# A change to a kernel

A Trainium2 kernel in raw Bass. Each change is traced through the code before it is run; then its result is given, and at the end why.

## The inputs

From the reference program:

~~~python
D_MODEL = 1024
BATCH = 1
SEQ = 2048
DEPTH = 1
MIX_WIDTH = D_MODEL
ATT_WIDTH = MIX_WIDTH // 2
CONV_WIDTH = MIX_WIDTH - ATT_WIDTH
ATT_HEADS = 4
ATT_DH = ATT_WIDTH // (2 * ATT_HEADS)
ATT_VH = 2 * ATT_DH
CONV_GROUPS = 8
CONV_K = 3
D_FF = ((8 * D_MODEL // 3 + 255) // 256) * 256
N_BUCKETS = 32
MAX_DISTANCE = 128
Q_BLOCK = 128
EPS = 1e-6
IN_WIDTH = 3 * ATT_WIDTH + 3 * CONV_WIDTH
kernel_name = 'hybrid_diffattn_shortconv_encoder'
_drawn_inputs = setup_inputs
def setup_inputs(seed: int = 0) -> dict:
    key = jax.random.key(seed)
    ks = jax.random.split(key, 20)
    f32 = jnp.float32
    nrm = lambda k, shape, scale: jax.random.normal(k, shape, f32) * scale
    return {
        'x': jax.random.normal(ks[0], (BATCH, SEQ, D_MODEL), f32),
        'norm_mix_g': 1.0 + nrm(ks[1], (DEPTH, D_MODEL), 0.02),
        'w_in': nrm(ks[2], (DEPTH, D_MODEL, IN_WIDTH), D_MODEL ** -0.5),
        'lambda_q1': nrm(ks[3], (DEPTH, ATT_DH), 0.1),
        'lambda_k1': nrm(ks[4], (DEPTH, ATT_DH), 0.1),
        'lambda_q2': nrm(ks[5], (DEPTH, ATT_DH), 0.1),
        'lambda_k2': nrm(ks[6], (DEPTH, ATT_DH), 0.1),
        'subln_g': 1.0 + nrm(ks[7], (DEPTH, ATT_VH), 0.02),
        'rel_bias': nrm(ks[8], (N_BUCKETS, ATT_HEADS), 0.5),
        'conv_w': nrm(ks[9], (DEPTH, CONV_K, CONV_WIDTH), CONV_K ** -0.5),
        'w_out': nrm(ks[10], (DEPTH, MIX_WIDTH, D_MODEL), MIX_WIDTH ** -0.5),
        'norm_ffn_g': 1.0 + nrm(ks[11], (DEPTH, D_MODEL), 0.02),
        'w_gate': nrm(ks[12], (DEPTH, D_MODEL, D_FF), D_MODEL ** -0.5),
        'w_up': nrm(ks[13], (DEPTH, D_MODEL, D_FF), D_MODEL ** -0.5),
        'w_down': nrm(ks[14], (DEPTH, D_FF, D_MODEL), D_FF ** -0.5),
        'final_g': 1.0 + nrm(ks[15], (D_MODEL,), 0.02),
    }
def setup_inputs(seed=0):
    import zlib
    import numpy as np
    out = dict(_drawn_inputs(seed))
    spreads = {}
    factors = {'lambda_q1': 4.691,
     'lambda_k1': 3.414,
     'lambda_q2': 8.0,
     'subln_g': 5.848,
     'norm_ffn_g': 4.87,
     'final_g': 2.859}
    for name, (base, spread) in spreads.items():
        noise = np.random.default_rng([zlib.crc32(name.encode()), seed]).standard_normal(out[name].shape)
        drawn = base * np.exp(spread * noise) if base else spread * noise
        out[name] = __import__('jax').numpy.asarray(drawn.astype(out[name].dtype))
    for name, factor in factors.items():
        out[name] = (out[name] * factor).astype(out[name].dtype)
    return out
~~~

## The kernel

This version passes the check below. Parts that the changes do not touch are left out, as marked.

~~~python
from contextlib import ExitStack
import concourse.bass as bass
from concourse import mybir
from concourse.alu_op_type import AluOpType as ALU
FP32 = mybir.dt.float32
F32R = mybir.dt.float32r
ACT = mybir.ActivationFunctionType
AXIS = mybir.AxisListType
P = 128
BANK = 512
SEQ, D = 2048, 1024
HEADS, DH = 4, 64
D_FF = 2816
EPS = 1e-6
LAM_INIT = 0.2
KT = D // P
# ... lines 17 to 21 left out
F_CHUNKS = D_FF // P
# ... lines 23 to 27 left out
def build(nc, x, norm_mix_g, w_in, lambda_q1, lambda_k1, lambda_q2, lambda_k2, subln_g, rel_bias, conv_w,
# ... lines 29 to 36 left out
    with ExitStack() as kept:
        def sem(name):
            return kept.enter_context(nc.semaphore(name))
        def keep(name, shape, dt=FP32):
            return kept.enter_context(nc.sbuf_tensor(name, shape, dt))
        identity = keep("identity", [P, P])
# ... lines 43 to 68 left out
        projected = front.enter_context(nc.psum_tensor("projected", [P, 4 * BANK], FP32))
        u_turned = front.enter_context(nc.psum_tensor("u_turned", [P, 2, KT, P], FP32))
# ... lines 71 to 118 left out
        scores = mid.enter_context(nc.psum_tensor("scores", [P, 2, HALF], FP32))
        tile_turned = mid.enter_context(nc.psum_tensor("tile_turned", [P, 2, 4, P], FP32))
        o_sum = mid.enter_context(nc.psum_tensor("o_sum", [P, BANK], FP32))
        o_norm = mid.enter_context(nc.psum_tensor("o_norm", [P, BANK], FP32))
# ... lines 123 to 173 left out
        def at(offset, name, shape, dt=FP32):
            return nc.alloc_sbuf_tensor_at(name, shape, dt, offset=origin + offset)
        SLOT = 16384
        tail = 7 * SLOT
        z_slot = [[at(SLOT * k + 8192 * n, f"z_{'hi' if n == 0 else 'lo'}_{k}", [P, 4, BANK], F32R) for n in range(2)] for k in range(7)]
        o_part = [at(3 * SLOT + 32768 * n, f"o_part_{'hi' if n == 0 else 'lo'}", [P, KT, D], F32R) for n in range(2)]
        o_raw = at(0, "o_raw", [P, KT, D])
        m_part = [at(tail + 8192 * n, f"m_part_{'hi' if n == 0 else 'lo'}", [P, 2, KT, P], F32R) for n in range(2)]
# ... lines 182 to 203 stand in the diff
        out_gain = at(4 * SLOT, "out_gain", [P, D])
        sink = at(5 * SLOT, "sink", [P, 4, D])
        row_sumsq = at(tail + 94208, "row_sumsq", [P, 16])
        row_mean = at(tail + 94272, "row_mean", [P, 16])
        row_rstd = at(tail + 94336, "row_rstd", [P, 16])
        y_sumsq = at(tail + 94400, "y_sumsq", [P, 16])
        y_mean = at(tail + 94464, "y_mean", [P, 16])
        y_rstd = at(tail + 94528, "y_rstd", [P, 16])
        banks = back_psum.enter_context(nc.psum_tensor("banks", [P, 8, BANK], FP32))
        back_psum.close()
        o_sums = [banks[:, 2 * n:2 * n + 2].rearrange("p b n -> p (b n)") for n in range(2)]
        z_turned = [banks[:, 4 + 2 * n:6 + 2 * n].rearrange("p b (k q) -> p (b k) q", q=P) for n in range(2)]
        c_bank = [banks[:, b] for b in (0, 1, 4, 5)]
        BANK_OF = (0, 1, 0, 2, 3, 2, 3)
        y_banks = [banks[:, b:b + 2].rearrange("p b n -> p (b n)") for b in (2, 6, 0, 4)]
        rows_dram = nc.dram_tensor("rows_x", (SEQ, D), FP32, kind="Internal").ap()
        z_dram = nc.dram_tensor("z_blocks", (2, 7, 4, P, BANK), FP32, kind="Internal").ap()
        hid_dram = nc.dram_tensor("hidden_t", (F_CHUNKS, P, SEQ), FP32, kind="Internal").ap()
        ORDER = [8 * half + i + 4 * b for half in range(2) for i in range(4) for b in range(2)]
        N_ROWS = len(ORDER)
        STEPS = 2 * F_CHUNKS
        mid_done = sem("mid_done")
        o_loaded = [sem(f"o_loaded_{i}") for i in range(KT)]
        m_loaded = [sem(f"m_loaded_{i}") for i in range(2)]
        rows_loaded = [sem(f"rows_loaded_{i}") for i in range(2)]
        rows_stored = [sem(f"rows_stored_{i}") for i in range(2)]
        ffn_gain_loaded, out_gain_loaded = sem("ffn_gain_loaded"), sem("out_gain_loaded")
        o_hi_ready, o_lo_ready, m_hi_ready, m_lo_ready = map(sem, ("o_hi_ready", "o_lo_ready", "m_hi_ready", "m_lo_ready"))
        o_summed, rows_added, row_sumsq_ready, row_mean_ready, row_rstd_ready = map(
            sem, ("o_summed", "rows_added", "row_sumsq_ready", "row_mean_ready", "row_rstd_ready"))
        z_ready, z_turned_ready, zt_ready, zt_sum_ready = map(sem, ("z_ready", "z_turned_ready", "zt_ready", "zt_sum_ready"))
# ... lines 235 to 241 stand in the diff
        hid_loaded = [sem(f"hid_loaded_{i}") for i in range(2)]
        down_loaded = [sem(f"down_loaded_{i}") for i in range(2)]
        y_rows_loaded = [sem(f"y_rows_loaded_{i}") for i in range(8)]
        f_hi_ready, f_lo_ready, y_ready, y_added = map(sem, ("f_hi_ready", "f_lo_ready", "y_ready", "y_added"))
        y_sumsq_ready, y_mean_ready, y_rstd_ready, out_ready = map(sem, ("y_sumsq_ready", "y_mean_ready", "y_rstd_ready", "out_ready"))
# ... lines 247 to 250 left out
        def _(sp):
# ... lines 252 to 254 left out
            def load_x(sb, j):
                sp.wait_ge(u_ready, 4 * sb + j + 1)
                rows = x_rows[sb * BANK + j * P:sb * BANK + (j + 1) * P, :] if isinstance(sb, int) else x_rows[bass.ds(sb * BANK + j * P, P), :]
# ... lines 258 to 326 left out
            def load_q(h, b):
                sp.wait_ge(q_ready, 4 * h + b + 1)
                for half in range(2):
                    src = qkv_dram[bass.ds(h + b // 4, 1), :, (b % 4) * BANK:(b % 4 + 1) * BANK]
                    sp.dma_start(q_stage[half * DH:(half + 1) * DH], src.rearrange("o (c r) s -> r (o c) s", c=2)).then_inc(q_loaded, 16)
            def load_k(h, j):
                sp.wait_ge(k_ready, 4 * h + j + 1)
                for half in range(2):
                    src = qkv_dram[bass.ds(h + HEADS, 1), :, j * BANK:(j + 1) * BANK]
# ... lines 336 to 382 left out
            def load_rows(n):
                i = ORDER[n]
                if n >= 2:
                    sp.wait_ge(rows_stored[n % 2], 16 * (n // 2))
                    sp.wait_ge(z_ready, n - 1)
                sp.dma_start(rows[:, n % 2], x_rows[i * P:(i + 1) * P, :]).then_inc(rows_loaded[n % 2], 16)
            def store_rows(n):
                i = ORDER[n]
                sp.wait_ge(rows_added, n + 1)
                sp.dma_start(rows_dram[i * P:(i + 1) * P, :], rows[:, n % 2]).then_inc(rows_stored[n % 2], 16)
            def store_z(pair):
                half, column = pair // 4, pair % 4 * P
                sp.wait_ge(zt_ready, 2 * pair + 2)
                for k, src in ((0, zt[:, 0, 0:4]), (2, zt[:, 0, 4:8]), (6, zt[:, 1, 4:8])):
                    sp.dma_start(z_dram[half, k, :, :, column:column + P].rearrange("k p t -> p k t"), src).then_inc(z_stored[half], 16)
                for n, k in ((0, 4), (1, 1), (2, 3), (3, 5)):
                    sp.wait_ge(zt_sum_ready, 4 * pair + n + 1)
                    sp.dma_start(z_dram[half, k, :, :, column:column + P].rearrange("k p t -> p k t"), zt_sum[:, n]).then_inc(z_stored[half], 16)
            load_m(0)
            sp.dma_start(o_raw[:, 0], w_out[0, 0:P, :]).then_inc(o_loaded[0], 16)
            load_m(1)
            for kt in range(1, KT):
                sp.dma_start(o_raw[:, kt], w_out[0, kt * P:(kt + 1) * P, :]).then_inc(o_loaded[kt], 16)
# ... lines 406 to 424 stand in the diff
                if n in (10, 11, 12, 13):
                    if n == 10:
                        sp.wait_ge(z_stored[0], 16 * 28)
                    else:
                        sp.wait_ge(z_lo_ready, n - 10)
                    sp.dma_start(z_stage[0][:, :, :], z_dram[0, n - 10].rearrange("k p t -> p k t")).then_inc(z_loaded[0], 16)
            def store_hid(half, step, chunk, b):
# ... lines 432 to 472 stand in the diff
                    if group >= 2:
                        sp.wait_ge(out_stored[slot], 16)
                    sp.dma_start(y_rows[:, slot], rows_dram[i * P:(i + 1) * P, :]).then_inc(y_rows_loaded[slot], 16)
            def load_down(group, chunk, slot, wait=True):
                if wait:
                    sp.wait_ge(f_lo_ready, 2 * (F_CHUNKS * group + chunk) - 2)
                sp.dma_start(hid_raw[:, slot], hid_dram[bass.ds(chunk, 1), :, group * BANK:(group + 1) * BANK].rearrange("o p t -> p (o t)")
                             ).then_inc(hid_loaded[slot], 16)
# ... lines 481 to 486 stand in the diff
            store_hid(1, STEPS - 1, F_CHUNKS - 1, 1)
            sp.wait_ge(product_ready, 7 * STEPS)
            load_y_rows(0)
            sp.dma_start(out_gain[:, :], final_g[0:1, :].to_broadcast([P, D])).then_inc(out_gain_loaded, 16)
            with sp.Fori(1, F_CHUNKS // 2) as pair:
                load_down(0, 2 * pair, 0)
                load_down(0, 2 * pair + 1, 1)
            for group in range(1, 4):
                if group == 2:
                    sp.wait_ge(hid_stored[0], 16 + 16 * STEPS)
# ... lines 497 to 506 left out
        def _(pool):
# ... lines 508 to 531 left out
            with pool.Fori(0, HEADS - 1) as h:
                for t in LATER:
                    attention_step(h, t)
            for t in LATER:
                attention_step(HEADS - 1, t)
            pool.sem_inc(mid_done, 1)
# ... lines 538 to 574 stand in the diff
                    pool.wait_ge(y_mean_ready, n + 1)
                    nc.gpsimd.tensor_tensor(y_rstd[:, n:n + 1], y_mean[:, n:n + 1], neg_half[:, 0:1], ALU.pow).then_inc(y_rstd_ready, 1)
                for j in range(4):
                    n = 4 * group + j
# ... lines 579 to 581 left out
        def _(act):
# ... lines 583 to 588 left out
            def square(sb, j):
                act.wait_ge(x_loaded[j % 2], 32 * sb + 16 * (j // 2) + 16)
                nc.scalar.activation(conv_y[:, (j % 2) * D:(j % 2 + 1) * D], x_tile[:, j % 2], ACT.Square,
                                     accum_out=sumsq[:, j:j + 1]).then_inc(sumsq_ready, 1)
# ... lines 593 to 676 left out
            def exponential(h, t, part):
                rows = exp_0[:, t % 4] if part == 0 else exp_1[:, t % 2]
                act.wait_ge(neg_max_ready, 32 * h + 2 * t + part + 1)
                nc.scalar.activation(rows, rows, ACT.Exp, bias=neg_max[:, t % 2, part:part + 1],
                                     accum_out=exp_sum[:, part, t % 16:t % 16 + 1]).then_inc(exp_ready, 1)
# ... lines 682 to 741 left out
            def split_m(n):
                act.wait_ge(m_loaded[n % 2], 32 * (n // 2) + 32)
                if n >= 2:
                    act.wait_ge(o_summed, n - 1)
                nc.scalar.activation(m_part[0][:, n % 2], m_raw[:, n % 2], ACT.Copy).then_inc(m_hi_ready, 1)
            def split_o(kt):
                act.wait_ge(o_loaded[kt], 16)
# ... lines 749 to 757 stand in the diff
                if pair and n % 2 == 0:
                    act.wait_ge(z_stored[(pair - 1) // 4], 16 * 7 * ((pair - 1) % 4 + 1))
                nc.scalar.activation(zt[:, n % 2], z_turned[n % 2], ACT.Copy).then_inc(zt_ready, 1)
            def split_z(half, k, stage, loads):
                act.wait_ge(z_loaded[stage], 16 * loads)
# ... lines 763 to 774 stand in the diff
            def copy_p_0(step):
                act.wait_ge(product_ready, 7 * step + 1)
                nc.scalar.activation(p_0[:, :], c_bank[0], ACT.Copy).then_inc(p_0_ready, 1)
            def silu_first(step):
                act.wait_ge(product_ready, 7 * step + 3)
                act.wait_ge(hid_ready, 2 * step - 1 + 2)
                nc.scalar.activation(silu_0[:, :], c_bank[0], ACT.Silu).then_inc(silu_0_ready, 1)
# ... lines 782 to 793 stand in the diff
            split_m(0)
            for kt in range(KT):
                split_o(kt)
            split_m(1)
            for n in range(N_ROWS):
                square_rows(n)
                if n + 2 < N_ROWS:
# ... lines 801 to 831 stand in the diff
                if parts_used:
                    act.wait_ge(y_ready, 4 * n - 4)
                nc.scalar.activation(hid_part[slot][0][:, :], hid_raw[:, slot], ACT.Copy).then_inc(f_hi_ready, 1)
                act.wait_ge(down_loaded[slot], 8 * F_CHUNKS * group + 8 * (chunk - slot) + 16)
                nc.scalar.activation(down_part[slot][0][:, :], down_raw[:, slot], ACT.Copy).then_inc(f_hi_ready, 1)
            def square_y(group, j):
                n = 4 * group + j
                act.wait_ge(y_added, n + 1)
                nc.scalar.activation(sink[:, j], y_rows[:, n % 8], ACT.Square, accum_out=y_sumsq[:, n:n + 1]).then_inc(y_sumsq_ready, 1)
# ... lines 841 to 858 left out
        def _(dve):
# ... lines 860 to 992 left out
            def attention_step(h, t):
# ... lines 994 to 1000 left out
                for what in DVE_ORDER[t % 4].split():
# ... lines 1002 to 1007 left out
                    if what == "r" and exists(h, t, -1):
                        tb, slot = (t - 1) % 16, (t - 1) % 2
# ... lines 1010 to 1054 left out
            def split_o(kt):
                dve.wait_ge(o_hi_ready, kt + 1)
                nc.vector.tensor_tensor(o_part[1][:, kt], o_raw[:, kt], o_part[0][:, kt].bitcast(FP32),
                                        ALU.subtract).then_inc(o_lo_ready, 1)
            def add_rows(n):
                dve.wait_ge(o_summed, n + 1)
                dve.wait_ge(rows_loaded[n % 2], 16 * (n // 2) + 16)
                nc.vector.tensor_tensor(rows[:, n % 2], o_sums[n % 2], rows[:, n % 2], ALU.add).then_inc(rows_added, 1)
            def norm_rows(n):
# ... lines 1064 to 1077 stand in the diff
                dve.wait_ge(product_ready, 7 * step + product + 1)
                dve.wait_ge(combined, 5 * step + after + 5)
                nc.vector.tensor_tensor(out_tile[:, :], c_bank[bank], addend[:, :], ALU.add).then_inc(combined, 1)
            def make_u_2(step):
                dve.wait_ge(hid_ready, 2 + 2 * step)
                dve.wait_ge(p_0_ready, step + 1)
                combine(step, u_2, 1, 1, p_0, 0)
            def make_u_3(step):
                combine(step, u_3, 3, 2, u_2, U2)
            def make_c_22(step):
                combine(step, up_1, 4, 3, u_3, U3)
            def make_c_21(step):
                combine(step, up_0, 5, 2, u_2, U2)
            def make_c_12(step):
                combine(step, u_2, 6, 3, u_2, U2)
            def hidden(step, b):
                if b == 0:
                    dve.wait_ge(silu_0_ready, step + 1)
                    dve.wait_ge(combined, 5 * step + C21 + 5)
                else:
# ... lines 1098 to 1104 stand in the diff
                    if k == 3:
                        make_u_3(step)
                    if k == 4:
                        make_c_22(step)
                    if k == 5:
                        make_c_21(step)
# ... lines 1111 to 1120 stand in the diff
                split_o(kt)
            split_m(1)
            for n in range(N_ROWS):
                add_rows(n)
                if n + 2 < N_ROWS:
                    split_m(n + 2)
# ... lines 1127 to 1164 stand in the diff
                nc.vector.tensor_tensor(hid_part[slot][1][:, :], hid_raw[:, slot], hid_part[slot][0][:, :].bitcast(FP32),
                                        ALU.subtract).then_inc(f_lo_ready, 1)
                dve.wait_ge(f_hi_ready, 2 * n + 2)
                nc.vector.tensor_tensor(down_part[slot][1][:, :], down_raw[:, slot], down_part[slot][0][:, :].bitcast(FP32),
                                        ALU.subtract).then_inc(f_lo_ready, 1)
            def add_y(group, j):
                n = 4 * group + j
                dve.wait_ge(y_ready, 4 * F_CHUNKS * group + 4 * (F_CHUNKS - 1) + j + 1)
                dve.wait_ge(y_rows_loaded[n % 8], 16 * (group // 2) + 16)
                nc.vector.tensor_tensor(y_rows[:, n % 8], y_banks[j], y_rows[:, n % 8], ALU.add).then_inc(y_added, 1)
            def mean_y(group, j):
                n = 4 * group + j
                dve.wait_ge(y_sumsq_ready, n + 1)
                nc.vector.tensor_scalar(y_mean[:, n:n + 1], y_sumsq[:, n:n + 1], 1.0 / D, EPS, ALU.mult, ALU.add).then_inc(y_mean_ready, 1)
            def norm_y(group, j):
                n = 4 * group + j
# ... lines 1181 to 1187 stand in the diff
            for group in range(4):
                for chunk in range(2, 6):
                    split_down(group, chunk, chunk % 2)
                    if group:
                        mean_y(group - 1, chunk - 2)
                        norm_y(group - 1, chunk - 2)
                with dve.Fori(3, F_CHUNKS // 2) as pair:
                    split_down(group, 2 * pair, 0)
                    split_down(group, 2 * pair + 1, 1)
# ... lines 1197 to 1206 left out
        def _(pe):
# ... lines 1208 to 1213 left out
            def product(bank, r, rows):
                for kt in range(KT):
                    for n, (w, u) in enumerate(((0, 0), (0, 1), (1, 0))):
                        last = nc.tensor.matmul(projected[:, bank * BANK:(bank + 1) * BANK], w_part[w][:, r, kt],
# ... lines 1218 to 1220 left out
            def turn_u(sb, j):
                pe.wait_ge(u_ready, 2 + 4 * sb + j + 1)
                pe.wait_ge(u_lo_ready, 4 * sb + j + 1)
                for kt in range(KT):
                    last = nc.tensor.transpose(u_turned[:, j % 2, kt], u_tile[:, j % 2, kt * P:(kt + 1) * P],
# ... lines 1226 to 1284 left out
            def value_part(h, t, e):
                for kt in range(2 * e, 2 * e + 2):
                    for n, (v, a) in enumerate(((0, 0), (0, 1), (1, 0))):
                        last = nc.tensor.matmul(o_sum[:, :], v_part[v][:, kt], a_t[a][:, kt],
# ... lines 1289 to 1299 left out
            def attention_step(h, t):
                groups = len(step_groups(h, t))
                for what in PE_ORDER[t % 4].split():
# ... lines 1303 to 1313 left out
                    if what == "M" and exists(h, t, -8):
                        pe.wait_ge(o_sq_ready, 4 * h + t // 4 - 1)
                        for j in range(4):
                            last = nc.tensor.matmul(o_norm[:, j:j + 1], o_sq[:, j * P:(j + 1) * P], mean_col[:, :], start=True, stop=True)
                        last.then_inc(o_mean_ready, 1)
                    if what == "R" and exists(h, t, -10):
                        pe.wait_ge(head_rstd_ready, 4 * h + t // 4 - 1)
                        for j in range(4):
                            last = nc.tensor.matmul(o_norm[:, j * P:(j + 1) * P], head_rstd[:, j:j + 1].to_broadcast([P, P]), identity[:, :],
# ... lines 1323 to 1338 left out
            def project_tile(n):
# ... lines 1340 to 1342 left out
                for kt in range(KT):
                    if n == 0:
                        pe.wait_ge(o_lo_ready, kt + 1)
                    for t, (m, w) in enumerate(((0, 0), (0, 1), (1, 0))):
                        for b in range(2):
                            last = nc.tensor.matmul(o_sums[n % 2][:, b * BANK:(b + 1) * BANK], m_part[m][:, n % 2, kt],
                                                    o_part[w][:, kt, b * BANK:(b + 1) * BANK], start=(kt == 0 and t == 0),
                                                    stop=(kt == KT - 1 and t == 2))
                last.then_inc(o_summed, 1)
            def turn_z(n):
                pe.wait_ge(z_ready, n + 1)
# ... lines 1354 to 1360 stand in the diff
                if fresh is not None:
                    pe.wait_ge(z_lo_ready, 7 * fresh + k + 1)
                if k == 0:
                    pe.wait_ge(silu_0_ready, step)
# ... lines 1365 to 1376 left out
                for kt in range(4):
                    for t, (w, z) in enumerate(((0, 0), (0, 1), (1, 0))):
                        last = nc.tensor.matmul(c_bank[BANK_OF[k]], w_slot[k][w][:, kt], z_slot[k][z][:, kt],
# ... lines 1380 to 1382 left out
            def first_product(k):
# ... lines 1384 to 1391 left out
                for kt in range(4):
                    for t, (w, z) in enumerate(((0, 0), (0, 1), (1, 0))):
                        last = nc.tensor.matmul(c_bank[BANK_OF[k]], w_slot[k][w][:, kt], z_slot[k][z][:, kt],
                                                start=(kt == 0 and t == 0 and k in (0, 1, 3, 4)), stop=(kt == 3 and t == 2),
                                                skip_group_check=True)
                last.then_inc(product_ready, 1)
            for n in range(N_ROWS):
# ... lines 1399 to 1410 stand in the diff
                for k in range(7):
                    block_product(step, k)
            for k in range(7):
                block_product(F_CHUNKS, k, 1)
            with pe.Fori(F_CHUNKS + 1, STEPS) as step:
                for k in range(7):
                    block_product(step, k)
            def down_chunk(group, chunk, slot, fresh=False, final=False):
                n = F_CHUNKS * group + chunk
                pe.wait_ge(f_lo_ready, 2 * n + 2)
                for j in range(4):
# ... lines 1422 to 1425 left out
                    for t, (h, w) in enumerate(((0, 0), (0, 1), (1, 0))):
                        for c in range(2):
                            last = nc.tensor.matmul(y_banks[j][:, c * BANK:(c + 1) * BANK], hid_part[slot][h][:, j * P:(j + 1) * P],
# ... lines 1429 to 1465 left out
~~~

## The check

Each version is built for the chip and then run in the instruction-level simulator with its race detector on. The run must end, and the outputs must be finite and agree with the reference within bounds. A version can fail by a data race, a semaphore race, a deadlock, NaN or inf, wrong values, a read of memory that it has not written, or a refusal by the build. The simulator fills memory that was never written with NaN and refuses most reads of bytes that still belong to an earlier tile. The race detector takes semaphore waits and drains, with what follows from them, as order. Queue order serves between TensorE's matmuls and transposes, except in the row-tile case below; on another engine it does not order a compute instruction's write after an earlier compute instruction's read, whatever the distance. It also counts as data races, when nothing orders them, two engines on one PSUM bank and 32-partition quadrant, reads included; two matmuls from different row tiles of one tiling mode into one bank and quadrant; and two Pool instructions in which different Q7 cores both read or both write the same 16 partitions, the cores being counted from each operand's start partition. A wait on an engine's compute instruction covers its earlier compute instructions. Most reads of SBUF or PSUM bytes last written under another tensor's name are refused, padding included.

## Change 1, to the kernel above

~~~diff
--- before.py
+++ after.py
@@ -182,22 +182,24 @@
         m_raw = at(tail + 16384, "m_raw", [P, 2, KT, P])
         ffn_gain = at(tail + 24576, "ffn_gain", [P, D])
         rows = at(tail + 28672, "rows", [P, 2, D])
-        z_tile = at(tail + 36864, "z_tile", [P, 2, D])
-        zt = at(tail + 45056, "zt", [P, 2, KT, P])
-        zt_sum = at(tail + 53248, "zt_sum", [P, 4, 4, P])
-        w_slot = [[at(tail + 4096 * k + 2048 * n, f"w_{'hi' if n == 0 else 'lo'}_{k}", [P, 4, P], F32R) for n in range(2)] for k in range(7)]
-        z_stage = [at(tail + 77824, "z_stage_0", [P, 4, BANK]), at(tail + 28672, "z_stage_1", [P, 4, BANK])]
+        z_tile = at(tail + 36864, "z_tile", [P, D])
+        zt = at(tail + 40960, "zt", [P, 2, KT, P])
+        zt_sum = at(tail + 49152, "zt_sum", [P, 4, 4, P])
+        w_at = [81920 + 4096 * k for k in range(3)] + [4096 * k for k in range(4)]
+        w_slot = [[at(tail + w_at[k] + 2048 * n, f"w_{'hi' if n == 0 else 'lo'}_{k}", [P, 4, P], F32R) for n in range(2)] for k in range(7)]
+        z_stage = [at(tail + 73728, "z_stage_0", [P, 4, BANK]), at(tail + 28672, "z_stage_1", [P, 4, BANK])]
+        p_0 = at(tail + 16384, "p_0", [P, BANK])
+        u_2 = at(tail + 18432, "u_2", [P, BANK])
+        u_3 = at(tail + 20480, "u_3", [P, BANK])
+        up_1 = at(tail + 22528, "up_1", [P, BANK])
+        up_0 = at(tail + 40960, "up_0", [P, BANK])
+        silu_0 = at(tail + 43008, "silu_0", [P, BANK])
         hid_stage = at(tail + 45056, "hid_stage", [P, 2, BANK])
-        u_3 = at(tail + 36864, "u_3", [P, BANK])
-        up_0 = at(tail + 38912, "up_0", [P, BANK])
-        up_1 = at(tail + 40960, "up_1", [P, BANK])
-        silu_0 = at(tail + 43008, "silu_0", [P, BANK])
-        gu_raw = at(tail + 61440, "gate_up_raw", [P, 2, KT, P])
-        w_sum = at(tail + 69632, "w_sum", [P, 4, 4, P])
-        p_0 = at(tail + 86016, "p_0", [P, BANK])
-        u_2 = at(tail + 88064, "u_2", [P, BANK])
-        down_raw = at(tail + 53248, "down_raw", [P, 2, D])
-        hid_raw = at(tail + 90112, "hid_raw", [P, 2, BANK])
+        g_raw = [at(tail + 57344, "gate_raw_0", [P, KT, P]), at(tail + 24576, "gate_raw_1", [P, KT, P])]
+        up_raw = [at(tail + 61440, "up_raw_0", [P, KT, P]), at(tail + 36864, "up_raw_1", [P, KT, P])]
+        w_sum = at(tail + 65536, "w_sum", [P, 4, 4, P])
+        down_raw = at(tail + 49152, "down_raw", [P, 2, D])
+        hid_raw = at(tail + 28672, "hid_raw", [P, 2, BANK])
         hid_part = [[at(SLOT * s + 2048 * n, f"hid_{'hi' if n == 0 else 'lo'}_{s}", [P, BANK], F32R) for n in range(2)] for s in range(2)]
         down_part = [[at(SLOT * s + 4096 + 4096 * n, f"down_{'hi' if n == 0 else 'lo'}_{s}", [P, D], F32R) for n in range(2)] for s in range(2)]
         y_rows = at(2 * SLOT, "y_rows", [P, 8, D])
@@ -235,7 +237,9 @@
         z_stored = [sem(f"z_stored_{i}") for i in range(2)]
         z_loaded = [sem(f"z_loaded_{i}") for i in range(2)]
         z_hi_ready, z_lo_ready = sem("z_hi_ready"), sem("z_lo_ready")
-        gu_loaded, w_sum_ready, w_hi_ready_2, w_lo_ready_2 = map(sem, ("gate_up_loaded", "w_sum_ready", "gate_up_hi_ready", "gate_up_lo_ready"))
+        z_placed = [sem(f"z_placed_{k}") for k in (4, 5, 6)]
+        gu_loaded = [sem(f"gate_up_loaded_{i}") for i in range(2)]
+        w_sum_ready, w_hi_ready_2, w_lo_ready_2 = map(sem, ("w_sum_ready", "gate_up_hi_ready", "gate_up_lo_ready"))
         product_ready, p_0_ready, combined, silu_0_ready, silu_1_ready, hid_ready = map(
             sem, ("product_ready", "p_0_ready", "combined", "silu_0_ready", "silu_1_ready", "hid_ready"))
         hid_stored = [sem(f"hid_stored_{i}") for i in range(2)]
@@ -406,19 +410,21 @@
             load_rows(0)
             load_rows(1)
             sp.dma_start(ffn_gain[:, :], norm_ffn_g[0:1, :].to_broadcast([P, D])).then_inc(ffn_gain_loaded, 16)
-            def load_gate_up(step, chunk):
-                sp.wait_ge(w_lo_ready_2, 7 * step)
-                for n, w in enumerate((w_gate, w_up)):
-                    sp.dma_start(gu_raw[:, n], w[0].rearrange("(kt p) n -> p kt n", p=P)[:, :, bass.ds(chunk * P, P)]
-                                 ).then_inc(gu_loaded, 16)
+            def load_gate_up(chunk, slot):
+                for raw, w in ((g_raw, w_gate), (up_raw, w_up)):
+                    sp.dma_start(raw[slot][:, :, :], w[0].rearrange("(kt p) n -> p kt n", p=P)[:, :, bass.ds(chunk * P, P)]
+                                 ).then_inc(gu_loaded[slot], 16)
             for n in range(N_ROWS):
                 if n + 2 < N_ROWS:
                     load_m(n + 2)
                 if n == 2:
-                    for g, w in enumerate((w_gate, w_up)):
-                        sp.dma_start(gu_raw[:, g], w[0].rearrange("(kt p) n -> p kt n", p=P)[:, :, 0:P]).then_inc(gu_loaded, 16)
+                    load_gate_up(0, 0)
                 if n % 2 == 0 and n >= 2:
                     store_z(n // 2 - 1)
+                if n == N_ROWS - 1:
+                    sp.wait_ge(o_summed, N_ROWS)
+                    for k in (4, 5, 6):
+                        sp.dma_start(z_slot[k][1][:, :, :].bitcast(FP32), z_dram[0, k].rearrange("k p t -> p k t")).then_inc(z_placed[k - 4], 16)
                 store_rows(n)
                 if n + 2 < N_ROWS:
                     load_rows(n + 2)
@@ -432,41 +438,41 @@
                 sp.wait_ge(hid_ready, 2 + 2 * step + b + 1)
                 sp.dma_start(hid_dram[bass.ds(chunk, 1), :, half * HALF + b * BANK:half * HALF + (b + 1) * BANK].rearrange("o p t -> p (o t)"),
                              hid_stage[:, b]).then_inc(hid_stored[b], 16)
-            def load_z_late(k):
-                sp.wait_ge(z_lo_ready, k - 1)
-                if k == 4:
-                    sp.wait_ge(z_ready, N_ROWS)
-                    sp.wait_ge(rows_stored[0], 16 * (N_ROWS // 2))
-                    sp.wait_ge(rows_stored[1], 16 * (N_ROWS // 2))
-                sp.dma_start(z_stage[(k + 1) % 2][:, :, :], z_dram[0, k].rearrange("k p t -> p k t")).then_inc(z_loaded[(k + 1) % 2], 16)
             def load_z_next(k):
                 sp.wait_ge(z_lo_ready, 7 + k - 1)
                 sp.wait_ge(z_stored[1], 16 * 28)
+                sp.wait_ge(rows_stored[k % 2], 16 * (N_ROWS // 2))
                 sp.dma_start(z_stage[k % 2][:, :, :], z_dram[1, k].rearrange("k p t -> p k t")).then_inc(z_loaded[k % 2], 16)
-            load_z_late(4)
+            def gate_up_step(half, step, chunk, slot, next_chunk=None):
+                if next_chunk is not None:
+                    sp.wait_ge(w_lo_ready_2, 7 * step + 7)
+                    load_gate_up(next_chunk, slot)
+                store_hid(half, step, chunk, 0)
+                store_hid(half, step, chunk, 1)
+            sp.wait_ge(z_ready, N_ROWS)
+            sp.wait_ge(z_turned_ready, N_ROWS)
+            load_gate_up(1, 1)
             store_z(N_ROWS // 2 - 1)
-            load_z_late(5)
-            load_z_late(6)
+            gate_up_step(0, 0, 0, 0, 2)
+            with sp.Fori(0, F_CHUNKS // 2 - 2) as pair:
+                gate_up_step(0, 2 * pair + 1, 2 * pair + 1, 1, 2 * pair + 3)
+                gate_up_step(0, 2 * pair + 2, 2 * pair + 2, 0, 2 * pair + 4)
+            gate_up_step(0, F_CHUNKS - 3, F_CHUNKS - 3, 1, F_CHUNKS - 1)
+            load_z_next(0)
+            gate_up_step(0, F_CHUNKS - 2, F_CHUNKS - 2, 0, 0)
+            load_z_next(1)
+            sp.wait_ge(w_lo_ready_2, 7 * F_CHUNKS)
             load_gate_up(1, 1)
-            store_hid(0, 0, 0, 0)
-            store_hid(0, 0, 0, 1)
-            with sp.Fori(1, F_CHUNKS - 1) as chunk:
-                load_gate_up(chunk + 1, chunk + 1)
-                store_hid(0, chunk, chunk, 0)
-                store_hid(0, chunk, chunk, 1)
-            load_z_next(0)
-            load_z_next(1)
-            load_gate_up(F_CHUNKS, 0)
             for k in range(2, 5):
                 load_z_next(k)
             store_hid(0, F_CHUNKS - 1, F_CHUNKS - 1, 0)
             load_z_next(5)
             load_z_next(6)
             store_hid(0, F_CHUNKS - 1, F_CHUNKS - 1, 1)
-            with sp.Fori(0, F_CHUNKS - 1) as chunk:
-                load_gate_up(chunk + F_CHUNKS + 1, chunk + 1)
-                store_hid(1, chunk + F_CHUNKS, chunk, 0)
-                store_hid(1, chunk + F_CHUNKS, chunk, 1)
+            with sp.Fori(0, F_CHUNKS // 2 - 1) as pair:
+                gate_up_step(1, 2 * pair + F_CHUNKS, 2 * pair, 0, 2 * pair + 2)
+                gate_up_step(1, 2 * pair + 1 + F_CHUNKS, 2 * pair + 1, 1, 2 * pair + 3)
+            gate_up_step(1, STEPS - 2, F_CHUNKS - 2, 0)
             def load_y_rows(group):
                 for j in range(4):
                     slot, i = group % 2 * 4 + j, 4 * group + j
@@ -481,6 +487,7 @@
                 sp.dma_start(down_raw[:, slot], w_down[0, bass.ds(chunk * P, P), :]).then_inc(down_loaded[slot], 16)
             sp.wait_ge(hid_stored[0], 16 + 16 * F_CHUNKS)
             sp.wait_ge(hid_stored[1], 16 + 16 * F_CHUNKS)
+            sp.wait_ge(z_lo_ready, 14)
             load_down(0, 0, 0, False)
             load_down(0, 1, 1, False)
             store_hid(1, STEPS - 1, F_CHUNKS - 1, 0)
@@ -538,37 +545,8 @@
             def rsqrt_row(n):
                 pool.wait_ge(row_mean_ready, n + 1)
                 nc.gpsimd.tensor_tensor(row_rstd[:, n:n + 1], row_mean[:, n:n + 1], neg_half[:, 0:1], ALU.pow).then_inc(row_rstd_ready, 1)
-            def sum_z(pair):
-                pool.wait_ge(zt_ready, 2 * pair + 2)
-                if pair:
-                    pool.wait_ge(z_stored[(pair - 1) // 4], 16 * 7 * ((pair - 1) % 4 + 1))
-                b11, b21, b12, b22 = zt[:, 0, 0:4], zt[:, 0, 4:8], zt[:, 1, 0:4], zt[:, 1, 4:8]
-                t1, t2, t3, t4 = (zt_sum[:, n] for n in range(4))
-                nc.gpsimd.tensor_tensor(t1, b12, b11, ALU.subtract).then_inc(zt_sum_ready, 1)
-                pool.wait_ge(zt_sum_ready, 4 * pair + 1)
-                nc.gpsimd.tensor_tensor(t2, b22, t1, ALU.subtract).then_inc(zt_sum_ready, 1)
-                nc.gpsimd.tensor_tensor(t3, b22, b12, ALU.subtract).then_inc(zt_sum_ready, 1)
-                pool.wait_ge(zt_sum_ready, 4 * pair + 2)
-                nc.gpsimd.tensor_tensor(t4, b21, t2, ALU.subtract).then_inc(zt_sum_ready, 1)
-            def sum_weights(step):
-                pool.wait_ge(gu_loaded, 32 * step + 32)
-                a11, a12, a21, a22 = gu_raw[:, 0, 0:4], gu_raw[:, 0, 4:8], gu_raw[:, 1, 0:4], gu_raw[:, 1, 4:8]
-                s1, s2, s3, s4 = (w_sum[:, n] for n in range(4))
-                nc.gpsimd.tensor_tensor(s1, a21, a22, ALU.add).then_inc(w_sum_ready, 1)
-                pool.wait_ge(w_sum_ready, 4 * step + 1)
-                nc.gpsimd.tensor_tensor(s2, s1, a11, ALU.subtract).then_inc(w_sum_ready, 1)
-                nc.gpsimd.tensor_tensor(s3, a11, a21, ALU.subtract).then_inc(w_sum_ready, 1)
-                pool.wait_ge(w_sum_ready, 4 * step + 2)
-                nc.gpsimd.tensor_tensor(s4, a12, s2, ALU.subtract).then_inc(w_sum_ready, 1)
             for n in range(N_ROWS):
                 rsqrt_row(n)
-                if n % 2 == 0 and n >= 2:
-                    sum_z(n // 2 - 1)
-                if n == 4:
-                    sum_weights(0)
-            sum_z(N_ROWS // 2 - 1)
-            with pool.Fori(1, STEPS) as step:
-                sum_weights(step)
             for group in range(4):
                 for j in range(4):
                     n = 4 * group + j
@@ -749,9 +727,9 @@
                 nc.scalar.activation(o_part[0][:, kt], o_raw[:, kt], ACT.Copy).then_inc(o_hi_ready, 1)
             def square_rows(n):
                 act.wait_ge(rows_added, n + 1)
-                if n >= 2:
-                    act.wait_ge(z_turned_ready, n - 1)
-                nc.scalar.activation(z_tile[:, n % 2], rows[:, n % 2], ACT.Square, accum_out=row_sumsq[:, n:n + 1]).then_inc(row_sumsq_ready, 1)
+                if n:
+                    act.wait_ge(z_turned_ready, n)
+                nc.scalar.activation(z_tile[:, :], rows[:, n % 2], ACT.Square, accum_out=row_sumsq[:, n:n + 1]).then_inc(row_sumsq_ready, 1)
             def evacuate_z(n):
                 act.wait_ge(z_turned_ready, n + 1)
                 pair = n // 2
@@ -763,12 +741,15 @@
                 if half:
                     act.wait_ge(product_ready, 7 * (F_CHUNKS - 1) + k + 1)
                 nc.scalar.activation(z_slot[k][0][:, :, :], z_stage[stage][:, :, :], ACT.Copy).then_inc(z_hi_ready, 1)
-            def split_w(step, k, first=False):
+            def split_placed_z(k):
+                act.wait_ge(z_placed[k - 4], 16)
+                nc.scalar.activation(z_slot[k][0][:, :, :], z_slot[k][1][:, :, :].bitcast(FP32), ACT.Copy).then_inc(z_hi_ready, 1)
+            def split_w(step, slot, k, first=False):
                 if not first:
                     act.wait_ge(product_ready, 7 * step - 7 + k + 1)
-                src, n_sum = ((gu_raw[:, 0, 0:4], 0), (w_sum[:, 1], 2), (gu_raw[:, 0, 4:8], 0), (w_sum[:, 2], 3), (w_sum[:, 0], 1),
-                              (gu_raw[:, 1, 4:8], 0), (w_sum[:, 3], 4))[k]
-                act.wait_ge(gu_loaded, 32 * step + 32)
+                src, n_sum = ((g_raw[slot][:, 0:4], 0), (w_sum[:, 1], 2), (g_raw[slot][:, 4:8], 0), (w_sum[:, 2], 3), (w_sum[:, 0], 1),
+                              (up_raw[slot][:, 4:8], 0), (w_sum[:, 3], 4))[k]
+                act.wait_ge(gu_loaded[slot], 16 * (step - slot) + 32)
                 if n_sum:
                     act.wait_ge(w_sum_ready, 4 * step + n_sum)
                 nc.scalar.activation(w_slot[k][0][:, :, :], src, ACT.Copy).then_inc(w_hi_ready_2, 1)
@@ -782,12 +763,12 @@
             def silu_second(step):
                 act.wait_ge(combined, 5 * step + C12 + 5)
                 nc.scalar.activation(u_2[:, :], u_2[:, :], ACT.Silu).then_inc(silu_1_ready, 1)
-            def gate_up_step(step, later=None):
+            def gate_up_step(step, slot, later=None):
                 copy_p_0(step)
                 for k in range(7):
                     if k == 2:
                         silu_first(step)
-                    split_w(step + 1, k)
+                    split_w(step + 1, 1 - slot, k)
                     if later:
                         later(k)
                 silu_second(step)
@@ -801,31 +782,35 @@
                     split_m(n + 2)
                 if n >= 1:
                     evacuate_z(n - 1)
+                if n == 6:
+                    for k in range(3):
+                        split_w(0, 0, k, True)
                 if n in (11, 12, 13):
                     split_z(0, n - 11, 0, n - 10)
             act.wait_ge(o_summed, N_ROWS)
-            for k in range(3):
-                split_w(0, k, True)
             split_z(0, 3, 0, 4)
-            split_w(0, 3, True)
+            split_w(0, 0, 3, True)
             copy_p_0(0)
+            for k in range(4, 7):
+                split_w(0, 0, k, True)
             evacuate_z(N_ROWS - 1)
-            split_z(0, 4, 1, 1)
-            split_w(0, 4, True)
-            split_z(0, 5, 0, 5)
-            split_w(0, 5, True)
-            act.wait_ge(z_ready, N_ROWS)
-            split_w(0, 6, True)
-            split_z(0, 6, 1, 2)
+            split_placed_z(4)
             silu_first(0)
-            for k in range(7):
-                split_w(1, k)
+            split_placed_z(5)
+            split_w(1, 1, 0)
+            split_w(1, 1, 1)
+            split_placed_z(6)
+            for k in range(2, 7):
+                split_w(1, 1, k)
             silu_second(0)
-            with act.Fori(1, F_CHUNKS - 1) as step:
-                gate_up_step(step)
-            gate_up_step(F_CHUNKS - 1, lambda k: split_z(1, k, k % 2, (6 if k % 2 == 0 else 3) + k // 2))
-            with act.Fori(F_CHUNKS, STEPS - 1) as step:
-                gate_up_step(step)
+            with act.Fori(0, F_CHUNKS // 2 - 1) as pair:
+                gate_up_step(2 * pair + 1, 1)
+                gate_up_step(2 * pair + 2, 0)
+            gate_up_step(F_CHUNKS - 1, 1, lambda k: split_z(1, k, k % 2, (5 if k % 2 == 0 else 1) + k // 2))
+            with act.Fori(F_CHUNKS // 2, F_CHUNKS - 1) as pair:
+                gate_up_step(2 * pair, 0)
+                gate_up_step(2 * pair + 1, 1)
+            gate_up_step(STEPS - 2, 0)
             def split_down(group, chunk, slot, parts_used=True):
                 n = F_CHUNKS * group + chunk
                 act.wait_ge(hid_loaded[slot], 8 * F_CHUNKS * group + 8 * (chunk - slot) + 16)
@@ -1064,14 +1049,43 @@
                 dve.wait_ge(row_sumsq_ready, n + 1)
                 nc.vector.tensor_scalar(row_mean[:, n:n + 1], row_sumsq[:, n:n + 1], 1.0 / D, EPS, ALU.mult, ALU.add).then_inc(row_mean_ready, 1)
                 dve.wait_ge(row_rstd_ready, n + 1)
-                nc.vector.scalar_tensor_tensor(z_tile[:, n % 2], rows[:, n % 2], row_rstd[:, n:n + 1], ffn_gain[:, :],
+                nc.vector.scalar_tensor_tensor(z_tile[:, :], rows[:, n % 2], row_rstd[:, n:n + 1], ffn_gain[:, :],
                                                ALU.mult, ALU.mult).then_inc(z_ready, 1)
             def split_z(half, k, stage):
                 dve.wait_ge(z_hi_ready, 7 * half + k + 1)
                 nc.vector.tensor_tensor(z_slot[k][1][:, :, :], z_stage[stage][:, :, :], z_slot[k][0][:, :, :].bitcast(FP32),
                                         ALU.subtract).then_inc(z_lo_ready, 1)
-            def split_w(step, k):
-                src = (gu_raw[:, 0, 0:4], w_sum[:, 1], gu_raw[:, 0, 4:8], w_sum[:, 2], w_sum[:, 0], gu_raw[:, 1, 4:8], w_sum[:, 3])[k]
+            def split_placed_z(k):
+                dve.wait_ge(z_hi_ready, k + 1)
+                raw = z_slot[k][1][:, :, :]
+                nc.vector.tensor_tensor(raw, raw.bitcast(FP32), z_slot[k][0][:, :, :].bitcast(FP32), ALU.subtract).then_inc(z_lo_ready, 1)
+            def sum_z(pair):
+                dve.wait_ge(zt_ready, 2 * pair + 2)
+                if pair:
+                    dve.wait_ge(z_stored[(pair - 1) // 4], 16 * 7 * ((pair - 1) % 4 + 1))
+                b11, b21, b12, b22 = zt[:, 0, 0:4], zt[:, 0, 4:8], zt[:, 1, 0:4], zt[:, 1, 4:8]
+                t1, t2, t3, t4 = (zt_sum[:, n] for n in range(4))
+                nc.vector.tensor_tensor(t1, b12, b11, ALU.subtract).then_inc(zt_sum_ready, 1)
+                nc.vector.tensor_tensor(t3, b22, b12, ALU.subtract).then_inc(zt_sum_ready, 1)
+                dve.wait_ge(zt_sum_ready, 4 * pair + 1)
+                nc.vector.tensor_tensor(t2, b22, t1, ALU.subtract).then_inc(zt_sum_ready, 1)
+                dve.wait_ge(zt_sum_ready, 4 * pair + 3)
+                nc.vector.tensor_tensor(t4, b21, t2, ALU.subtract).then_inc(zt_sum_ready, 1)
+            def sum_weights(step, slot, n):
+                a11, a12, a21, a22 = g_raw[slot][:, 0:4], g_raw[slot][:, 4:8], up_raw[slot][:, 0:4], up_raw[slot][:, 4:8]
+                s1, s2, s3, s4 = (w_sum[:, i] for i in range(4))
+                if n == 0:
+                    dve.wait_ge(gu_loaded[slot], 16 * (step - slot) + 32)
+                    dve.wait_ge(w_lo_ready_2, 7 * step)
+                    nc.vector.tensor_tensor(s1, a21, a22, ALU.add).then_inc(w_sum_ready, 1)
+                    dve.wait_ge(w_sum_ready, 4 * step + 1)
+                    nc.vector.tensor_tensor(s2, s1, a11, ALU.subtract).then_inc(w_sum_ready, 1)
+                else:
+                    nc.vector.tensor_tensor(s3, a11, a21, ALU.subtract).then_inc(w_sum_ready, 1)
+                    dve.wait_ge(w_sum_ready, 4 * step + 2)
+                    nc.vector.tensor_tensor(s4, a12, s2, ALU.subtract).then_inc(w_sum_ready, 1)
+            def split_w(step, slot, k):
+                src = (g_raw[slot][:, 0:4], w_sum[:, 1], g_raw[slot][:, 4:8], w_sum[:, 2], w_sum[:, 0], up_raw[slot][:, 4:8], w_sum[:, 3])[k]
                 dve.wait_ge(w_hi_ready_2, 7 * step + k + 1)
                 nc.vector.tensor_tensor(w_slot[k][1][:, :, :], src, w_slot[k][0][:, :, :].bitcast(FP32), ALU.subtract).then_inc(w_lo_ready_2, 1)
             def combine(step, out_tile, product, bank, addend, after):
@@ -1098,7 +1112,7 @@
                     dve.wait_ge(silu_1_ready, step + 1)
                 dve.wait_ge(hid_stored[b], 16 * step + 16)
                 nc.vector.tensor_tensor(hid_stage[:, b], (up_0, up_1)[b][:, :], (silu_0, u_2)[b][:, :], ALU.mult).then_inc(hid_ready, 1)
-            def gate_up_step(step, later=None, split=True):
+            def gate_up_step(step, slot, later=None, next_sums=True):
                 for k in range(7):
                     if k == 1:
                         make_u_2(step)
@@ -1111,10 +1125,13 @@
                         hidden(step, 0)
                     if k == 6:
                         make_c_12(step)
-                    if split:
-                        split_w(step + 1, k)
+                    split_w(step + 1, 1 - slot, k)
+                    if k == 1:
+                        sum_weights(step + 1, 1 - slot, 1)
                     if later:
                         later(k)
+                if next_sums:
+                    sum_weights(step + 2, slot, 0)
                 hidden(step, 1)
             split_m(0)
             for kt in range(KT):
@@ -1127,38 +1144,50 @@
                 if n == 0:
                     dve.wait_ge(ffn_gain_loaded, 16)
                 norm_rows(n)
+                if n % 2 == 0 and n >= 2:
+                    sum_z(n // 2 - 1)
+                if n == 4:
+                    sum_weights(0, 0, 0)
+                    sum_weights(0, 0, 1)
+                if n == 6:
+                    for k in range(3):
+                        split_w(0, 0, k)
                 if n in (11, 12, 13):
                     split_z(0, n - 11, 0)
-            for k in range(3):
-                split_w(0, k)
             split_z(0, 3, 0)
-            split_w(0, 3)
+            split_w(0, 0, 3)
             make_u_2(0)
-            split_z(0, 4, 1)
-            split_w(0, 4)
+            for k in range(4, 7):
+                split_w(0, 0, k)
+            split_placed_z(4)
+            sum_z(N_ROWS // 2 - 1)
             make_u_3(0)
-            split_z(0, 5, 0)
-            split_w(0, 5)
+            split_placed_z(5)
+            sum_weights(1, 1, 0)
+            split_w(1, 1, 0)
             make_c_22(0)
-            split_w(0, 6)
-            split_z(0, 6, 1)
-            split_w(1, 0)
-            split_w(1, 1)
+            split_w(1, 1, 1)
+            split_placed_z(6)
+            sum_weights(1, 1, 1)
+            split_w(1, 1, 2)
+            dve.wait_ge(z_stored[1], 16 * 28)
             make_c_21(0)
-            dve.wait_ge(z_stored[1], 16 * 28)
+            split_w(1, 1, 3)
             hidden(0, 0)
-            split_w(1, 2)
-            split_w(1, 3)
-            split_w(1, 4)
+            split_w(1, 1, 4)
             make_c_12(0)
-            split_w(1, 5)
-            split_w(1, 6)
+            split_w(1, 1, 5)
+            split_w(1, 1, 6)
+            sum_weights(2, 0, 0)
             hidden(0, 1)
-            with dve.Fori(1, F_CHUNKS - 1) as step:
-                gate_up_step(step)
-            gate_up_step(F_CHUNKS - 1, lambda k: split_z(1, k, k % 2))
-            with dve.Fori(F_CHUNKS, STEPS - 1) as step:
-                gate_up_step(step)
+            with dve.Fori(0, F_CHUNKS // 2 - 1) as pair:
+                gate_up_step(2 * pair + 1, 1)
+                gate_up_step(2 * pair + 2, 0)
+            gate_up_step(F_CHUNKS - 1, 1, lambda k: split_z(1, k, k % 2))
+            with dve.Fori(F_CHUNKS // 2, F_CHUNKS - 1) as pair:
+                gate_up_step(2 * pair, 0)
+                gate_up_step(2 * pair + 1, 1)
+            gate_up_step(STEPS - 2, 0, next_sums=False)
             def split_down(group, chunk, slot):
                 n = F_CHUNKS * group + chunk
                 dve.wait_ge(f_hi_ready, 2 * n + 1)
@@ -1181,7 +1210,13 @@
                 dve.wait_ge(y_rstd_ready, n + 1)
                 nc.vector.scalar_tensor_tensor(y_rows[:, n % 8], y_rows[:, n % 8], y_rstd[:, n:n + 1], out_gain[:, :],
                                                ALU.mult, ALU.mult).then_inc(out_ready, 1)
-            gate_up_step(STEPS - 1, split=False)
+            make_u_2(STEPS - 1)
+            make_u_3(STEPS - 1)
+            make_c_22(STEPS - 1)
+            make_c_21(STEPS - 1)
+            hidden(STEPS - 1, 0)
+            make_c_12(STEPS - 1)
+            hidden(STEPS - 1, 1)
             split_down(0, 0, 0)
             split_down(0, 1, 1)
             dve.wait_ge(out_gain_loaded, 16)
@@ -1354,7 +1389,7 @@
                 if n >= 2:
                     pe.wait_ge(zt_ready, n - 1)
                 for kt in range(KT):
-                    last = nc.tensor.transpose(z_turned[n % 2][:, kt], z_tile[:, n % 2, kt * P:(kt + 1) * P], identity[:, :])
+                    last = nc.tensor.transpose(z_turned[n % 2][:, kt], z_tile[:, kt * P:(kt + 1) * P], identity[:, :])
                 last.then_inc(z_turned_ready, 1)
             def block_product(step, k, fresh=None):
                 pe.wait_ge(w_lo_ready_2, 7 * step + k + 1)
@@ -1399,12 +1434,12 @@
                 project_tile(n)
                 if n >= 1:
                     turn_z(n - 1)
-            pe.wait_ge(rows_added, N_ROWS)
+            pe.wait_ge(rows_added, N_ROWS - 1)
             first_product(0)
             first_product(1)
             turn_z(N_ROWS - 1)
             first_product(2)
-            pe.wait_ge(zt_ready, N_ROWS)
+            pe.wait_ge(zt_ready, N_ROWS - 1)
             for k in range(3, 7):
                 first_product(k)
             with pe.Fori(1, F_CHUNKS) as step:
~~~

### Trace

1. The diff, hunk by hunk:
- Layout: `z_tile` becomes one 4096-byte slot. `zt`, `zt_sum`, `w_slot`, `z_stage_0`, `p_0`, `u_2`, `u_3`, `up_1`, `up_0`, `silu_0`, `w_sum`, `down_raw` and `hid_raw` move. `g_raw` and `up_raw` get two slots.
- Semaphores: `z_placed` is new, `gu_loaded` is split in two.
- SP: two-slot `load_gate_up`; z blocks 4-6 go straight into `z_slot[k][1]`; `load_z_late` goes; steps run in pairs; a `z_lo_ready` 14 wait is added.
- Pool: `sum_z` and `sum_weights` leave for DVE.
- ACT and DVE: single `z_tile`, `split_placed_z`, slot arguments, new prologue order, paired loops.
- PE: single `z_tile`, and waits lowered to `N_ROWS - 1`.

2. Byte map, relative to `tail`:
- w3-w6 0..16384, over `m_part`.
- `p_0`, `u_2`, `u_3`, `up_1` 16384..24576, over `m_raw`.
- `g_raw[1]` 24576..28672, over `ffn_gain`.
- `z_stage_1` 28672..36864, over `rows`; `hid_raw` 28672..32768.
- `up_raw[1]` 36864..40960, over `z_tile`.
- `zt` 40960..49152, shared with `up_0` 40960..43008, `silu_0` 43008..45056 and `hid_stage` 45056..49152.
- `zt_sum` 49152..57344, then `down_raw`.
- `g_raw[0]` and `up_raw[0]` to 65536, `w_sum` to 73728, `z_stage_0` to 81920, w0-w2 to 94208, where `row_sumsq` begins. The total has not grown.

3. Is the single `z_tile` guarded? `square_rows(n)` waits `z_turned_ready >= n`, so `turn_z(n-1)` has finished reading. At n=1 that is 1, at n=15 it is 15. PE issues `turn_z(n-1)` after `project_tile(n)`, and `rows_added` n+1 comes after that projection, so no cycle forms. DVE writes after `row_sumsq_ready`. Closed.

4. Do the lowered PE waits collide in PSUM? Products 0 and 1 use banks 0 and 1, which are `o_sums[0]`, last read by `add_rows(14)`; `rows_added` 15 covers it. Row 15 uses banks 2 and 3. Products 3-6 use banks 4 and 5, which are `z_turned[0]`, read by `evacuate_z(14)`; `zt_ready` 15 covers that.

5. Placed z blocks: `z_slot[4..6]` lie over `o_part`. SP does `sp.wait_ge(o_summed, N_ROWS)` before the DMA, and the n=10 wait for `z_stored[0]` 448 covers the `z_dram[0]` source. ACT waits `z_placed`, DVE waits `z_hi_ready`, and the in-place subtraction uses identical patterns under one tensor name. `z_hi` and `z_lo` count 5, 6, 7 in order. Closed by those waits.

6. Weight pipeline counts. Step s needs `gu_loaded[s%2]` of `16*(s-slot)+32`: s=0 gives 32, s=1 gives 32, s=22 gives 384 (12 loads of 32), s=43 gives 704 (22 loads). SP loads step+2 after `w_lo_ready_2` 7*step+7. The last read of that slot is s4's, and split 6 follows s4. The SP loops cover steps 1..18, 19, 20, 21, 22..41, 42 and 43. DVE covers 1..20, 21, 22..41, 42, then 43 by hand. `sum_weights(step+2, slot, 0)` waits `7*(step+2)`, reached by the split just before it. At step 21 it needs load 23, issued by SP after `7 * F_CHUNKS` = 154, which is met during step 20. No cycle.

7. Sums on DVE: s2 waits for s1, s4 waits count 2, t2 waits 1 and t4 waits 3 (t1, t3, t2). The Trainium skill on VectorE says a same-engine read after a write is unsafe without a semaphore; these waits supply it. `store_z` takes sums in slot order: its wait for t2 at count 2 could be met by t1 and t3, because the increments now come in the order t1, t3, t2. The list reads `((0, 4), (1, 1), (2, 3), (3, 5))`: n=1 waits `4*pair + 2` and copies `zt_sum[:, 1]`, which is t2. Count 2 is reached by t1 and t3 alone. Thus SP may start a DMA of t2 before DVE has written it. The old Pool order was t1, t2, t3, t4, where count 2 meant t2. This is an unordered read for every pair, starting with pair 0 at n=2.

8. How soon does that occur? `store_z(0)` waits `zt_ready` 2, then issues its DMAs and waits counts 1, 2, 3, 4. DVE issues t2 only after t1's wait, with t3 before it. After count 2 (t3 complete) SP sends the DMA of `zt_sum[:, 1]`. No other line orders it with the write of t2. For pair 0 those bytes have not been written under `zt_sum` until t2, so bytes not yet written could also be read, depending on timing. DMA start latency against one 512-element DVE operation makes the data likely to be fresh, yet the ordering is absent.

9. Does anything guard `silu_0` over `zt[:, 0, 4:8]`? ACT runs `evacuate_z(15)`, `split_placed_z(4)`, then `silu_first(0)`, which waits `product_ready` 3 and `hid_ready` 1. Product 2 is not tied to `z_stored[1]`, nor to `sum_z(7)`. The `store_z(7)` DMA of `zt[:, 0, 4:8]` and DVE's t4 read of `b21` therefore have no order with ACT's write of 43008..45056. DVE's `dve.wait_ge(z_stored[1], 16 * 28)` covers `up_0` and `hid_stage`, not ACT. The initial increments of `hid_ready` and some waits inside `first_product` are left out; no printed line ties either to that store. Formerly `silu_0` lay over `z_tile`, whose last read `z_turned_ready` 16 covered.

10. Other overlays: `p_0` and `u_2` follow `o_summed` 16 or `product_ready`. `load_gate_up(1, 1)` follows `z_ready` 16 and `z_turned_ready` 16. `load_z_next(0)` then `load_z_next(1)` wait both `rows_stored` semaphores before `z_stage_1` is filled. `hid_raw` follows `z_lo_ready` 14. These close.

11. Weighing: two places lack an order. The earliest is `store_z` reading t2 on a count that t3 can supply, from pair 0 on; the later is `silu_first(0)` overwriting `zt`. Both are accesses to SBUF that no semaphore orders, and the detector judges order rather than timing. A read of unwritten bytes in pair 0 is possible but needs a DMA quicker than the DVE operation. The forecast is a data race.

Verdict before the run: it fails with a data race (chance of passing: 3 in 100).

### Result

The version failed with a data race.

~~~text
RaceCondition: Single-core race (core 0)
READ(zt_sum_73) without proper synchronization with prior op WRITE(zt_sum_73) which is DVE instruction #1526, but this READ is only synchronized with DVE instructions through #1525. The current op is SDMA packets on HWDGE queue of SP (qSPDynamicHW) engines 0,1,2,3,4,5,6,7,8,9,10,11,12,13,14,15 (#241 on engine 0).
Prior Instruction I-5585 : DVE TensorTensor wait:S[zt_sum_ready]>=1 out=[dt.float32@zt_sum_73_set+512:[[2048, 128], [1, 512]]] in=[dt.float32@zt_72_set+1536:[[2048, 128], [1, 512]], dt.float32@zt_sum_73_set:[[2048, 128], [1, 512]]] op=AluOpType.subtract  update:S[zt_sum_ready]++1
Current Instruction I-773 :  SP DMACopy wait:S[zt_sum_ready]>=2 out=[dt.float32@z_blocks_set+262144:[[512, 128], [65536, 4], [1, 128]]] in=[dt.float32@zt_sum_73_set+512:[[2048, 128], [128, 4], [1, 128]]] queue=qSPDynamicHW mode=Copy oob_is_err=True cce_op=AluOpType.bypass single_packet=False ant_dge_precooked=True  update:S[z_stored_0]+=16
~~~

## Trying a fix

Step 7 found this fault: I-5585 is DVE's t2, writing `zt_sum` at +512 as #1526, and I-773 is SP's copy of `zt_sum[:, 1]` after count 2, covered only through #1525, t3. The repair must count in DVE's order t1, t3, t2, t4. Step 9's unguarded `silu_0` write needs ACT to wait for the last z stores.

~~~diff
--- before.py
+++ after.py
@@ -400,6 +400,6 @@
                 for k, src in ((0, zt[:, 0, 0:4]), (2, zt[:, 0, 4:8]), (6, zt[:, 1, 4:8])):
                     sp.dma_start(z_dram[half, k, :, :, column:column + P].rearrange("k p t -> p k t"), src).then_inc(z_stored[half], 16)
-                for n, k in ((0, 4), (1, 1), (2, 3), (3, 5)):
-                    sp.wait_ge(zt_sum_ready, 4 * pair + n + 1)
+                for count, (n, k) in enumerate(((0, 4), (2, 3), (1, 1), (3, 5)), 1):
+                    sp.wait_ge(zt_sum_ready, 4 * pair + count)
                     sp.dma_start(z_dram[half, k, :, :, column:column + P].rearrange("k p t -> p k t"), zt_sum[:, n]).then_inc(z_stored[half], 16)
             load_m(0)
@@ -796,4 +796,5 @@
             evacuate_z(N_ROWS - 1)
             split_placed_z(4)
+            act.wait_ge(z_stored[1], 16 * 28)
             silu_first(0)
             split_placed_z(5)
~~~

SP now copies t2 at count 3 and t3 at count 2, still with seven stores per pair. `z_stored[1]` at 448 covers the last reads of `zt`, t4's included, before ACT writes `silu_0`. The new wait could deadlock if `store_z(7)` needed that write or anything behind it on ACT; `evacuate_z(15)` and `split_placed_z(4)` precede it on ACT, and `sum_z(7)` needs nothing later. The remaining risk is a hidden fault in the many moved tiles or left-out lines, so a pass is likelier than not. Chance of passing: 77 in 100.

The patched version passed the check.

The run confirms both hunks together; on a chip the patched version was not run. The first cures the named fault, since SP now counts in the order of the sums' increments. No run tested the first hunk alone, so the need for the second rests on reading the code, and some lines of `first_product` are left out. The second makes ACT hold `silu_first(0)` and the splits behind it until all stores that `z_stored[1]` counts have landed. DVE's sums stay as changed.

## Why change 1 failed

The deciding rule is the code's count: a wait covers only the increments without which its count cannot be reached, and one counting semaphore does not name its instructions. Before the change, Pool's order matched the slot order that `store_z` still used, which protected the copy.

On a chip the order is equally absent. The Trainium skill on the architecture says that engines synchronize only through semaphores, so the DMA may carry old bytes into `z_dram`. Whether the DMA's start delay usually hides this is not run.

The trace in hindsight. Step 7 decided it: count 2 "is reached by t1 and t3 alone". Two side statements of the trace are false, though neither changes the forecast. Step 1 lists `silu_0` among the tensors that move, but it stays at `tail + 43008`; it is `zt` that moves under it. Step 6 says that the last read of a weight slot is s4's, but `split_w` with k = 5 reads `up_raw[slot][:, 4:8]` after s4; the step's conclusion holds because split 6 follows split 5 as well.

Step 8's guess that the data is likely to be fresh was not tested, and its possible read of unwritten bytes was not the reported outcome. Step 9's second fault, `silu_first(0)` overwriting `zt[:, 0, 4:8]`, was never reported; it rested partly on left-out lines of `first_product` and the semaphore start. The patched version adds `act.wait_ge(z_stored[1], 16 * 28)` before that write; 28 is 4 pairs times 7 stores. That count also covers t4's read, since the last store follows t4.

To carry over. When instructions that share one counting semaphore are reordered, recheck in every consumer, including DMA code that the diff does not touch, which instruction each count now stands for.
